# A change to a kernel

A Trainium2 kernel in raw Bass. Each change is traced through the code before it is run; then its result is given, and at the end why.

## The inputs

From the reference program:

~~~python
D_MODEL = 1024
BATCH = 1
SEQ = 256
DEPTH = 2
GRID_W = 64
Q_BLOCK = 128
HEAD_DIM = 64
N_BRANCH = 4
BRANCH_W = 256
MLA_HEADS = 4
MLA_NOPE = 64
MLA_ROPE = 32
MLA_V = 64
MLA_Q_LORA = 192
MLA_KV_LORA = 128
DIL_GROUPS = ((128, 1), (512, 4), (2048, 16))
DIL_N_GROUPS = 3
DIL_HEADS = 4
GQA_Q_HEADS = 4
GQA_KV_HEADS = 2
DIFF_HEADS = 4
DIFF_D = 32
DIFF_V = 64
D_FF = 3584
N_EXPERTS = 8
TOP_K = 2
D_EXPERT = 3584
ROPE_THETA = 10000.0
LN_EPS = 1e-5
RMS_EPS = 1e-6
DIFF_NORM_EPS = 1e-5
DEEPNORM_ALPHA = (2 * DEPTH) ** 0.25
DEEPNORM_BETA = (8 * DEPTH) ** -0.25
IN_SPLITS = (
    MLA_Q_LORA,
    MLA_KV_LORA,
    MLA_ROPE,
    3 * DIL_N_GROUPS * DIL_HEADS * HEAD_DIM,
    GQA_Q_HEADS * HEAD_DIM,
    2 * GQA_KV_HEADS * HEAD_DIM,
    2 * DIFF_HEADS * 2 * DIFF_D,
    DIFF_HEADS * DIFF_V,
    N_BRANCH * D_MODEL,
)
N_IN = sum(IN_SPLITS)
kernel_name = 'hybrid_gated_mixer_encoder'
_drawn_inputs = setup_inputs
def setup_inputs(seed: int = 0) -> dict:
    key = jax.random.key(seed)
    ks = iter(jax.random.split(key, 32))
    L = DEPTH
    n_even = (DEPTH + 1) // 2
    n_odd = DEPTH // 2
    def nrm(shape, scale):
        return jax.random.normal(next(ks), shape, jnp.float32) * scale
    def gain(shape):
        return 1.0 + nrm(shape, 0.02)
    return {
        'x': nrm((BATCH, SEQ, D_MODEL), 1.0),
        'ln_emb_g': gain((D_MODEL,)),
        'ln_emb_b': nrm((D_MODEL,), 0.02),
        'w_in': nrm((L, D_MODEL, N_IN), D_MODEL ** -0.5),
        'b_gate': nrm((L, N_BRANCH, D_MODEL), 0.02),
        'mla_q_norm': gain((L, MLA_Q_LORA)),
        'mla_kv_norm': gain((L, MLA_KV_LORA)),
        'mla_w_uq': nrm((L, MLA_Q_LORA, MLA_HEADS * (MLA_NOPE + MLA_ROPE)), MLA_Q_LORA ** -0.5),
        'mla_w_ukv': nrm((L, MLA_KV_LORA, MLA_HEADS * (MLA_NOPE + MLA_V)), MLA_KV_LORA ** -0.5),
        'gqa_q_norm': gain((L, HEAD_DIM)),
        'gqa_k_norm': gain((L, HEAD_DIM)),
        'diff_lambda': nrm((L, 4, DIFF_D), 0.1),
        'diff_subln': gain((L, DIFF_V)),
        'w_branch': nrm((L, N_BRANCH, BRANCH_W, D_MODEL), BRANCH_W ** -0.5),
        'w_out': nrm((L, D_MODEL, D_MODEL), D_MODEL ** -0.5 * DEEPNORM_BETA),
        'ln1_g': gain((L, D_MODEL)),
        'ln1_b': nrm((L, D_MODEL), 0.02),
        'ffn_w13': nrm((n_even, D_MODEL, 2 * D_FF), D_MODEL ** -0.5),
        'ffn_w2': nrm((n_even, D_FF, D_MODEL), D_FF ** -0.5 * DEEPNORM_BETA),
        'moe_router': nrm((n_odd, D_MODEL, N_EXPERTS), D_MODEL ** -0.5),
        'moe_w13': nrm((n_odd, N_EXPERTS, D_MODEL, 2 * D_EXPERT), D_MODEL ** -0.5),
        'moe_w2': nrm((n_odd, N_EXPERTS, D_EXPERT, D_MODEL), D_EXPERT ** -0.5 * DEEPNORM_BETA),
        'ln2_g': gain((L, D_MODEL)),
        'ln2_b': nrm((L, D_MODEL), 0.02),
    }
def setup_inputs(seed=0):
    import zlib
    import numpy as np
    out = dict(_drawn_inputs(seed))
    spreads = {}
    factors = {'b_gate': 8.0,
     'mla_q_norm': 8.0,
     'mla_kv_norm': 8.0,
     'gqa_q_norm': 8.0,
     'gqa_k_norm': 8.0,
     'diff_subln': 8.0}
    for name, (base, spread) in spreads.items():
        noise = np.random.default_rng([zlib.crc32(name.encode()), seed]).standard_normal(out[name].shape)
        drawn = base * np.exp(spread * noise) if base else spread * noise
        out[name] = jnp.asarray(drawn.astype(out[name].dtype))
    for name, factor in factors.items():
        out[name] = (out[name] * factor).astype(out[name].dtype)
    return out
~~~

## The kernel

This version passes the check below. Parts that the changes do not touch are left out, as marked.

~~~python
import math
from contextlib import ExitStack
import numpy as np
import concourse.bass as bass
from concourse import mybir
F32 = mybir.dt.float32
F32R = mybir.dt.float32r
I32 = mybir.dt.int32
ALU = mybir.AluOpType
ACT = mybir.ActivationFunctionType
AX = mybir.AxisListType
P = 128
D = 1024
S = 256
NT = S // P
DK = D // P
DEPTH = 2
GRID_W = 64
FF = 3584
NE = 8
TOP_K = 2
MAX_ITEMS = NE + 1
NBR = 4
BW = 256
QL, KVL, MR = 192, 128, 32
HD = 64
DIL_GROUPS = ((128, 1), (512, 4), (2048, 16))
ALPHA = (2 * DEPTH) ** 0.25
LN_EPS, RMS_EPS, DIFF_EPS = 1e-5, 1e-6, 1e-5
FAR = 1e30
HALF = P // 2
NOWHERE = 1e6
C_TOK = (0, 352)
C_FEAT = 352
C_DV = 1888
C_DQK = 3168
C_DIFFV = 3680
C_GATE = 3936
CH = 2048
RAW = 6
RAW_MIX = 3
SPL = 3
AHEAD = 2
FB = 512
NB = FF // FB
SLOTS = [(C_DQK, 512, True), (C_DIFFV, 256, False)] + \
        [(C_FEAT + 512 * i, 512, True) for i in range(3)] + \
        [(C_DV, 512, False), (C_DV + 512, 256, False), (C_DV + 768, 512, False), (0, 352, False)]
SLOTS_DIFF, SLOTS_DIL = 2, 7
def expert_order():
    order = []
    for j in range(NB):
        order += [("a", j, 0), ("a", j, 1), ("b", j, 0), ("b", j, 1)]
        if j:
            order += [("w", j - 1, 0), ("w", j - 1, 1)]
    return order + [("w", NB - 1, 0), ("w", NB - 1, 1)]
ORDER = expert_order()
def turned_before(i, one):
    m, j, half = ORDER[i]
    if one:
        return j - 1 if (m, half) == ("b", 0) and j else NB - 1 if (m, j, half) == ("w", NB - 2, 1) else None
    if (m, j, half) == ("a", 1, 1):
        return 0
    if i and ORDER[i - 1][0] == "w" and ORDER[i - 1][2] == 1:
        return ORDER[i - 1][1] + 1
    return None
def take_after(i, one):
    return turned_before(i + 1, one) if i + 1 < len(ORDER) else None
NX = len(ORDER)
N_PROJ = 2 * len(SLOTS)
N_GATE = 5 * NBR
N_OUT = 4
N_MIX = N_PROJ + N_GATE + N_OUT
MIX_WIDTH = [4 * SLOTS[i // 2][1] for i in range(N_PROJ)] + [CH] * (N_GATE + N_OUT)
assert NX % RAW == 0 and N_MIX % RAW == 0 and NX % SPL == 0 and N_MIX % SPL == 0
def mix_base(l):
    return l * (N_MIX + NX)
DENSE_BASE = N_MIX
MOE_BASE = mix_base(1) + N_MIX
def slot_at(i):
    return i % RAW if DENSE_BASE <= i < DENSE_BASE + NX or i >= MOE_BASE else i % RAW_MIX
def loads_at(i):
    return sum(slot_at(q) == slot_at(i) for q in range(i + 1))
LOADS = [sum(slot_at(q) == r for q in range(MOE_BASE)) for r in range(RAW)]
def width_at(i):
    for l in range(DEPTH):
        if mix_base(l) <= i < mix_base(l) + N_MIX:
            return MIX_WIDTH[i - mix_base(l)]
    return CH
BRANCHES = (3, 1, 0, 2)
DIFF, DIL, LATE = range(3)
PARTS = [[("diff", h, t, m) for h in range(4) for t in range(NT) for m in range(2)],
# ... lines 93 to 95 left out
N_UNIT = sum(len(u) for u in PARTS)
def unit_base(l, part):
    return l * N_UNIT + sum(len(PARTS[q]) for q in range(part))
N_PREP = 6
def side_plan():
    plan = {}
    def put(at, pieces):
        for piece in pieces:
            while at >= 2 * N_PROJ and (at - 2 * N_PROJ) % 10 == 9:
                at += 1
            plan.setdefault(divmod(at, 2), []).append(piece)
            at += 1
        return at
# ... lines 109 to 124 left out
SIDE = side_plan()
EVAC = {"dil": (1, 1), "diff": (1, 0), "mla": (0, 1), "gqa": (0, 1)}
EVACS = [(0, 0)]
# ... lines 128 to 130 left out
def scale_of(kind):
    return {"mla": 96 ** -0.5, "gqa": HD ** -0.5}.get(kind, 1.0)
K_ID = 0
K_DIST = 128
K_MC = K_DIST + 4 * 384
K_MS = K_MC + 2 * 32
K_GC = K_MS + 2 * 32
K_GS = K_GC + 2 * 64
K_ALL = K_GS + 2 * 64
R_IOTA = 0
R_TRI = R_IOTA + S
R_ONES = R_TRI + P
R_TIE = R_ONES + P
R_ITEM = R_TIE + 64
R_ALL = R_ITEM + MAX_ITEMS * NE
# ... lines 146 to 165 left out
def router_constants():
    k = np.zeros((P, R_ALL), np.float32)
    p, e = np.arange(P), np.arange(64)
    k[:, R_IOTA:R_IOTA + S] = np.arange(S)[None, :]
    k[:, R_TRI:R_TRI + P] = p[:, None] < p[None, :]
    k[:, R_ONES:R_ONES + P] = 1.0
    k[:, R_TIE:R_TIE + 64] = (e % 8 < e // 8)[None, :]
    k[:, R_ITEM:R_ALL] = (np.arange(MAX_ITEMS * NE) // NE)[None, :]
    return k
def encoder(nc, a):
    with ExitStack() as ctx:
        def sb(name, shape, dt=F32):
            return ctx.enter_context(nc.sbuf_tensor(name, shape, dt))
        def sem(name):
            return ctx.enter_context(nc.semaphore(name))
# ... lines 181 to 196 left out
        work = sb("work", [P, 13760])
        ps = ctx.enter_context(nc.psum_tensor("banks", [P, 8, 512], F32))
        def at(off, n):
            return work[:, off:off + n]
# ... lines 201 to 242 left out
        def table(rows, n, name="i"):
            off = next(places)
            for _ in range(rows * n - 1):
                next(places)
            return at(off, rows * n).rearrange(f"p (r {name}) -> p r {name}", r=rows)
        logit, rank, sel, expo = (table(NT, NE) for _ in range(4))
        slot_gate = table(2 * NT, NE)
        slot, gate = slot_gate[:, 0:NT, :], slot_gate[:, NT:2 * NT, :]
        cmp_a, cmp_b = table(NT, NE * NE), table(NT, NE * NE)
        item_sg = table(2 * NT, MAX_ITEMS)
        item_slot, item_gate = item_sg[:, 0:NT, :], item_sg[:, NT:2 * NT, :]
        item_four = table(2 * NT, MAX_ITEMS * NE).rearrange("p r (m e) -> p r m e", e=NE)
        item_hot, item_tmp = table(MAX_ITEMS, NE), table(MAX_ITEMS, NE)
        item_e, item_k, ends = table(1, MAX_ITEMS)[:, 0, :], table(1, MAX_ITEMS)[:, 0, :], table(1, NE)[:, 0, :]
        tiles_of = table(3, NE)
        r_raw = table(DK, NE)
        logitT = at(1536, S)
        r_split = sb("r_split", [P, DK, 2 * NE], F32R)
        w_uq0, w_uq1 = small[:, 0:384], small[0:64, 384:768]
        w_ukv = small[:, 768:1280]
        g_q, g_kv = small[:, 1280:1472], small[:, 1472:1600]
        g_gqa, g_sub = small[:, 1600:1984], small[:, 1984:2048]
        chunk_loaded = [sem(f"chunk_loaded{i}") for i in range(RAW)]
        hi_done, lo_done = sem("hi_done"), sem("lo_done")
        chunk_used = sem("chunk_used")
        phase_done = sem("phase_done")
        x_loaded, start_loaded, gains_loaded = sem("x_loaded"), sem("start_loaded"), sem("gains_loaded")
        ident_loaded, const_loaded = sem("ident_loaded"), sem("const_loaded")
        params_loaded, bias_loaded = sem("params_loaded"), sem("bias_loaded")
        router_loaded, stored = sem("router_loaded"), sem("stored")
        dve_step = sem("dve_step")
        turned4, turn_hi = sem("turned4"), sem("turn_hi")
        proj_used = [sem("proj_used_act"), sem("proj_used_dve")]
        var_ready, std_ready = sem("var_ready"), sem("std_ready")
        lam_sum, lam_exp = sem("lam_sum"), sem("lam_exp")
        scores, negmax, exps = sem("scores"), sem("negmax"), sem("exps")
        prob_turned, pv_done, out_taken = sem("prob_turned"), sem("pv_done"), sem("out_taken")
        branch_turned, branch_hi, branch_lo = sem("branch_turned"), sem("branch_hi"), sem("branch_lo")
        diff_normed = sem("diff_normed")
        turned_taken = [sem("turned_taken_act"), sem("turned_taken_dve")]
        prep_dve, prep_act, prep_pe = sem("prep_dve"), sem("prep_act"), sem("prep_pe")
        gate_biased, gate_open, branch_used = sem("gate_biased"), sem("gate_open"), sem("branch_used")
        branch_made = sem("branch_made")
        turn_lo, tile_made = sem("turn_lo"), sem("tile_made")
        silu_done, hid_made, hid_turned = sem("silu_done"), sem("hid_made"), sem("hid_turned")
        hidT_hi_done, hidT_lo_done = sem("hidT_hi_done"), sem("hidT_lo_done")
        x_hi_done, x_lo_done = sem("x_hi_done"), sem("x_lo_done")
        y_free, acc_added = sem("y_free"), sem("acc_added")
        picked, gathered, pick_turned, pickT_ready = sem("picked"), sem("gathered"), sem("pick_turned"), sem("pickT_ready")
        scattered = sem("scattered")
        pick_doubled, a_summed = sem("pick_doubled"), sem("a_summed")
        gathered2, x2_hi_done, x2_lo_done = sem("gathered2"), sem("x2_hi_done"), sem("x2_lo_done")
        ln_tile = sem("ln_tile")
        router_hi, router_lo, logits_done = sem("router_hi"), sem("router_lo"), sem("logits_done")
        logits_copied, logits_turned = sem("logits_copied"), sem("logits_turned")
        expo_in, expo_out, sel_done, counted, items_known = sem("expo_in"), sem("expo_out"), sem("sel_done"), sem("counted"), sem("items_known")
        block = ctx.enter_context(nc.Block())
        def bank(i):
            return ps[:, i, :]
        def token_dst(c0, n, t):
            if c0 == 0:
                return cqkv[:, t, :]
            if c0 < C_DV + 768:
                return dilv[:, t, c0 - C_DV:c0 - C_DV + n]
            return gqa[:, t, :] if c0 == C_DV + 768 else diffv[:, t, :]
        def turns_before(l, part, i):
            if part == DIL and i < 2:
                return 4 * l
            return 4 * l + (0, 1, 3 if i >= 11 else 2)[part]
        class Steps:
            def __init__(self, eng, s, base=0):
                self.eng, self.s, self.base, self.n = eng, s, base, 0
            def __call__(self, ins):
                self.n += 1
                ins.then_inc(self.s, 1)
                self.eng.wait_ge(self.s, self.base + self.n)
        class Phases:
            def __init__(self, eng):
                self.eng, self.n = eng, 0
            def __call__(self):
                self.n += 1
                self.eng.drain().then_inc(phase_done, 1)
                self.eng.wait_ge(phase_done, 3 * self.n)
        @block.sync
        def _(sp):
            x = a["x"][0].rearrange("(t p) d -> t p d", p=P)
            for t in range(NT):
                sp.dma_start(h[:, t, :], x[t]).then_inc(x_loaded, 16)
            sp.dma_start(ident, a["consts"][:, K_ID:K_ID + P]).then_inc(ident_loaded, 16)
            sp.dma_start(small[:, 0:D], a["ln_emb_g"].partition_broadcast(P)).then_inc(start_loaded, 16)
            sp.dma_start(small[:, D:2 * D], a["ln_emb_b"].partition_broadcast(P)).then_inc(start_loaded, 16)
            def load(pos, i, src, width, k):
                static = isinstance(pos, int)
                s = slot_at(pos + i) if static else i % RAW
                if not static:
                    sp.wait_ge(lo_done, pos + (i - RAW + 1))
# ... lines 339 to 387 left out
            def expert(pos, w13, w2, chunks=range(NX)):
                for i in chunks:
                    m, j, half = ORDER[i % NX]
                    if m == "w":
                        load(pos, i, w2[:, 4 * j + 2 * half:4 * j + 2 * half + 2, :], CH, 2)
                    else:
                        c0 = j * FB + (FF if m == "b" else 0)
                        load(pos, i, w13[:, 4 * half:4 * half + 4, c0:c0 + FB], CH, 4)
# ... lines 396 to 417 left out
        def _(pe):
            phase = Phases(pe)
            def three(out, l_hi, l_lo, r_hi_, r_lo_, start, stop):
                pe.matmul(out, l_hi, r_hi_, start=start, stop=False, skip_group_check=True)
                pe.matmul(out, l_hi, r_lo_, start=False, stop=False, skip_group_check=True)
                return pe.matmul(out, l_lo, r_hi_, start=False, stop=stop, skip_group_check=True)
            def two(out, packed, r_hi_, r_lo_, start, stop):
                pe.matmul(out, packed, r_hi_, start=start, stop=False, skip_group_check=True)
                return pe.matmul(out, packed, r_lo_, start=False, stop=stop, skip_group_check=True)
            def chunk(pos, i):
                pe.wait_ge(lo_done, pos + (i + 1))
                return w_hi[:, i % SPL, :], w_lo[:, i % SPL, :]
            def turn(src, after):
                for b in range(4):
                    t, half = b // 2, b % 2
                    pe.wait_ge(ln_tile, NT * after + t + 1)
                    for i in range(4):
                        c = (4 * half + i) * P
                        mm = pe.transpose(bank(b)[:, i * P:(i + 1) * P], src[:, t, c:c + P], ident)
                    mm.then_inc(turned4, 1)
            def turn_mixed(l):
                pe.wait_ge(exps, (l + 1) * N_UNIT)
                for b in range(4):
                    c, t = b // 2, b % 2
                    pe.wait_ge(branch_used, 16 * l + 12 + b + 1)
                    for i in range(4):
                        x = c * 512 + i * P
                        mm = pe.transpose(bank(4 + b)[:, i * P:(i + 1) * P], mixed[:, t, x:x + P], ident)
                    mm.then_inc(turned4, 1)
            def side(l, i, half):
                for piece in SIDE.get((i, half), []):
                    if piece[0] == "unit":
                        unit(l, piece[1], piece[2])
                    elif piece[0] == "prep":
                        prepare(l, piece[1])
                    elif piece[0] == "turn":
                        turn_branch(l, piece[1])
# ... lines 455 to 494 left out
            def operands(kind, hd, t, m):
# ... lines 496 to 511 left out
                return [(gT[0:64, hd, q], gT[0:64, 4 + kv, :],
                         [gqa[:, kt, 384 + kv * HD:384 + (kv + 1) * HD] for kt in range(NT)])]
            def unit(l, part, i):
                us, base = PARTS[part], unit_base(l, part)
                turned = i - 2 if 2 <= i < len(us) + 2 else None
                if turned is not None:
                    u, kind = base + turned, us[turned][0]
                    pe.wait_ge(exps, u + 1)
                    for e in range(2):
                        if EVACS[u][e]:
                            pe.wait_ge(turned_taken[e], EVACS[u][e])
                    if turns_before(l, part, i):
                        pe.wait_ge(branch_lo, turns_before(l, part, i))
                    if kind == "dil" and i >= 4:
                        pe.wait_ge(out_taken, base + i - 3)
# ... lines 527 to 530 left out
                if i < len(us):
                    u, kind = base + i, us[i][0]
                    if i == 0:
                        if part == LATE:
                            pe.wait_ge(prep_act, 8 * (l + 1))
                            pe.wait_ge(prep_dve, 5 * (l + 1))
                        else:
                            for e in range(2):
                                pe.wait_ge(proj_used[e], l * len(SLOTS) + (SLOTS_DIFF if part == DIFF else SLOTS_DIL))
                    if part == LATE and i >= 2:
                        pe.wait_ge(exps, u - 1)
                    elif part == DIFF and i >= 2:
                        pe.wait_ge(negmax, u - 1)
                    elif part != LATE and u:
                        pe.wait_ge(negmax, u)
                    for g, (q, k, _v) in enumerate(operands(*us[i])):
# ... lines 547 to 656 left out
            def gather(item, tile, banks, done):
                for r in range(2):
                    for i in range(4):
                        d = (4 * r + i) * P
                        for t in range(NT):
                            mm = pe.matmul(bank(banks + r)[:, i * P:(i + 1) * P], h[:, t, d:d + P],
                                           pick[:, t, tile * P:(tile + 1) * P], start=(t == 0), stop=(t == 1))
                    mm.then_inc(done, 1)
            def turn_picks(tiles, b):
                for i in range(tiles):
                    for t in range(NT):
                        mm = pe.transpose(bank(b)[:, (2 * i + t) * P:(2 * i + t + 1) * P],
                                          pick_g[:, t, i * P:(i + 1) * P], ident)
                mm.then_inc(pick_turned, 1)
            def expert(pos, g, tiles, item=None, packed=False):
# ... lines 672 to 679 left out
                for i, (m, j, half) in enumerate(ORDER):
                    jt = turned_before(i, one)
                    if jt is not None:
                        pe.wait_ge(hid_made, g * NB + (jt + 1))
                        for t in range(tiles):
                            rows = HALF if packed and t else P
                            for q in range(4):
                                mm = pe.transpose(bank(7 if one else 2 + t)[:, q * P:q * P + rows],
# ... lines 688 to 698 left out
                    if m in "ab":
                        if one and j >= 2 and half == 0:
                            pe.wait_ge(hid_made, g * NB + (j - 1))
                        if not one and j and half == 0:
                            if m == "a":
                                pe.wait_ge(silu_done, g * NB + j)
                            else:
                                pe.wait_ge(hidT_lo_done, g * NB + j)
                        for t in range(tiles):
                            b = (j % 2 if one else t) + (2 if m == "b" else 0)
# ... lines 709 to 716 left out
                    else:
                        if half == 0:
                            pe.wait_ge(hidT_lo_done, g * NB + (j + 1))
                        for t in range(tiles):
                            for kk in range(2):
                                for c in range(2):
                                    w = slice(kk * D + c * 512, kk * D + (c + 1) * 512)
                                    o = j % 2 if one else t
                                    out, k = bank(4 + 2 * t + c), 2 * half + kk
                                    first, last = (j, half, kk) == (0, 0, 0), (j, half, kk) == (NB - 1, 1, 1)
                                    if packed and t:
                                        mm = two(out, hidT_hi[o][:, k, :], hi[:, w], lo[:, w], first, last)
# ... lines 729 to 765 left out
            def mixer(l):
                turn(h, 2 * l)
                phase()
                project(l)
                gates(l)
                turn_mixed(l)
                output(l)
                turn(h, 2 * l + 1)
                phase()
# ... lines 775 to 796 left out
        def _(act):
            phase = Phases(act)
            def split(pos, i, width=CH):
                q = i % SPL
                if isinstance(pos, int):
                    s = slot_at(pos + i)
                    act.wait_ge(chunk_loaded[s], 16 * loads_at(pos + i))
                else:
                    s = i % RAW
                    act.wait_ge(chunk_loaded[s], item_loads[0] + 16 * (LOADS[s] + i // RAW + 1))
                if not (isinstance(pos, int) and pos + i < SPL):
                    act.wait_ge(chunk_used, pos + (i - SPL + 1))
                act.activation(w_hi[:, q, 0:width], raw[:, s, 0:width], ACT.Copy).then_inc(hi_done, 1)
            item_loads = [0]
            def take_turned(n, dst_hi, first=0):
                for b in range(4):
                    t, half = (b % 2, b // 2) if first else (b // 2, b % 2)
                    act.wait_ge(turned4, 4 * n + b + 1)
                    act.activation(dst_hi[:, 4 * half:4 * half + 4, t * P:(t + 1) * P],
                                   bank(first + b).rearrange("p (k t) -> p k t", k=4), ACT.Copy).then_inc(turn_hi, 1)
            def load_gains(g, b):
                act.dma_start(small[:, 0:D], g.partition_broadcast(P)).then_inc(gains_loaded, 16)
                act.dma_start(small[:, D:2 * D], b.partition_broadcast(P)).then_inc(gains_loaded, 16)
            def norm_std(n):
                act.activation(stat[:, 94:95], ident[:, 0:1], ACT.Sqrt)
                act.wait_ge(var_ready, n + 1)
                act.activation(stat[:, 16:32], stat[:, 0:16], ACT.Sqrt).then_inc(std_ready, 1)
            def ahead(i):
                split(0, i + AHEAD, width_at(i + AHEAD))
# ... lines 826 to 843 left out
            def project(l):
                base = mix_base(l)
                for s, (c0, n, feat) in enumerate(SLOTS):
                    for half in range(2):
# ... lines 848 to 859 left out
                        side(l, 2 * s + half, 1)
            def unit(l, part, i):
                us, base = PARTS[part], unit_base(l, part)
                if i < len(us):
                    u, kind = base + i, us[i][0]
                    n = 3 * S if kind == "dil" else S
                    act.wait_ge(negmax, u + 1)
                    if part == LATE and i >= 3:
                        act.wait_ge(prob_turned, u - 2)
                    src = bank(4 + i % 2)[:, 0:n] if part == LATE else prob[:, i % 3, 0:n]
                    act.activation(prob[:, i % 3, 0:n], src, ACT.Exp, bias=stat[:, 32 + i % 2:33 + i % 2],
                                   scale=scale_of(kind), accum_out=stat[:, 36 + i % 4:37 + i % 4]).then_inc(exps, 1)
# ... lines 872 to 919 left out
            def load_bias(l, q):
                act.dma_start(gate_bias, a["b_gate"][l][BRANCHES[q]].partition_broadcast(P)).then_inc(bias_loaded, 16)
            def output(l):
                for q in range(N_OUT):
                    ahead(mix_base(l) + N_PROJ + N_GATE + q)
            def take_x(item, tile, banks, at_, ready, slots=P):
                for r in range(2):
                    act.wait_ge(at_, 2 * item + (r + 1))
                    act.activation(xT_hi[:, 4 * r:4 * r + 4, tile * P:tile * P + slots],
                                   bank(banks + r).rearrange("p (k s) -> p k s", k=4)[:, :, 0:slots], ACT.Copy).then_inc(ready, 1)
            def expert(pos, g, tiles, item=None, packed=False):
# ... lines 931 to 933 left out
                if moe and not one:
                    take_x(item, 1, 6, gathered2, x2_hi_done, HALF if packed else P)
                    act.wait_ge(pick_turned, item + 1)
                    act.activation(pick_gT, bank(3).rearrange("p (i t) -> p i t", i=2), ACT.Copy).then_inc(pickT_ready, 1)
                for i, (m, j, half) in enumerate(ORDER):
# ... lines 939 to 942 left out
                    if (m, half) == ("a", 1):
                        act.wait_ge(chunk_used, pos + (i + 1))
                        if j:
                            act.wait_ge(hid_made, g * NB + j)
                        for t in range(tiles):
                            if packed and t:
                                act.wait_ge(a_summed, item * NB + (j + 1))
                                last = act.activation(silu[0:HALF, t, :], silu[0:HALF, t, :], ACT.Silu)
                            else:
                                last = act.activation(silu[:, t, :], bank(j % 2 if one else t), ACT.Silu)
                        last.then_inc(silu_done, 1)
                    jt = take_after(i, one)
                    if jt is not None:
                        act.wait_ge(hid_turned, g * NB + (jt + 1))
                        for t in range(tiles):
                            n = HALF if packed and t else P
                            src = bank(7 if one else 2 + t).rearrange("p (k s) -> p k s", k=4)
                            last = act.activation(hidT_hi[jt % 2 if one else t][:, :, 0:n], src[:, :, 0:n], ACT.Copy)
# ... lines 961 to 970 left out
            def route():
                act.wait_ge(logits_done, 1)
                act.activation(logitT[0:2 * NE, :], bank(0)[0:2 * NE, 0:S], ACT.Copy).then_inc(logits_copied, 1)
                act.wait_ge(expo_in, 1)
                for t in range(NT):
                    act.activation(expo[:, t, :], logit[:, t, :], ACT.Exp, bias=stat[:, 40 + t:41 + t]).then_inc(expo_out, 1)
# ... lines 977 to 1023 left out
        def _(dve):
            phase = Phases(dve)
            step = Steps(dve, dve_step)
            def split(pos, i, width=CH):
                s, q = slot_at(pos + i) if isinstance(pos, int) else i % RAW, i % SPL
                dve.wait_ge(hi_done, pos + (i + 1))
                dve.tensor_tensor(w_lo[:, q, 0:width], raw[:, s, 0:width], w_hi[:, q, 0:width].bitcast(F32),
                                  ALU.subtract).then_inc(lo_done, 1)
            def ahead(i):
                split(0, i + AHEAD, width_at(i + AHEAD))
            def take_turned(n, dst_hi, dst_lo, first=0):
                for b in range(4):
                    t, half = (b % 2, b // 2) if first else (b // 2, b % 2)
                    x = (slice(None), slice(4 * half, 4 * half + 4), slice(t * P, (t + 1) * P))
                    dve.wait_ge(turn_hi, 4 * n + b + 1)
                    dve.tensor_tensor(dst_lo[x], bank(first + b).rearrange("p (k t) -> p k t", k=4),
                                      dst_hi[x].bitcast(F32), ALU.subtract).then_inc(turn_lo, 1)
            def std(n):
                dve.wait_ge(std_ready, n + 1)
                r, v = stat[:, 16:32], stat[:, 0:16]
                step(dve.reciprocal(r, r))
                step(dve.tensor_tensor(v, v, r, ALU.mult))
                step(dve.tensor_tensor(v, v, r, ALU.mult))
                step(dve.tensor_scalar(v, v, -0.5, 1.5, ALU.mult, ALU.add))
                step(dve.tensor_tensor(r, r, v, ALU.mult))
# ... lines 1049 to 1104 left out
            def diff_lambda(l):
                init = 0.8 - 0.6 * math.exp(-0.3 * l)
                dve.wait_ge(params_loaded, 16 * N_PARAM * (l + 1))
                lp = lamp[:, :, :].rearrange("p (m w) d -> p m w d", w=2)
                prod = gate_pr[:, 0, 0:64].rearrange("p (m d) -> p m d", m=2)
                step(dve.tensor_tensor(prod, lp[:, :, 0, :], lp[:, :, 1, :], ALU.mult))
                dve.tensor_reduce(stat[:, 48:50], prod, AX.X, ALU.add).then_inc(lam_sum, 1)
                dve.wait_ge(lam_exp, l + 1)
                step(dve.tensor_tensor(stat[:, 52:53], stat[:, 51:52], stat[:, 50:51], ALU.subtract))
                step(dve.tensor_scalar(stat[:, 52:53], stat[:, 52:53], -init, None, ALU.add))
            def unit(l, part, i):
                us, base = PARTS[part], unit_base(l, part)
                if i < len(us):
                    u = base + i
# ... lines 1119 to 1123 left out
                    if i >= 3:
                        dve.wait_ge(prob_turned, u - 2)
                    if part != LATE:
                        for g in range(3 if kind == "dil" else 1):
                            slope = 2.0 ** (-8.0 * (4 * g + hd + 1) / 12) if kind == "dil" else 2.0 ** (-8.0 * (hd + 1) / 4)
# ... lines 1129 to 1152 left out
                if i >= 3:
# ... lines 1154 to 1165 left out
                    else:
                        step(dve.tensor_scalar(dst, o, r, None, ALU.mult))
                    dve.engine_nop().then_inc(out_taken, 1)
            def prep_var(l):
                for e in range(2):
                    dve.wait_ge(proj_used[e], (l + 1) * len(SLOTS))
                step(dve.memset(stat[:, 0:16], 1.0))
                step(dve.tensor_tensor(sq_c, cqkv[:, :, 0:QL + KVL], cqkv[:, :, 0:QL + KVL], ALU.mult))
                dve.tensor_reduce(stat[:, 0:2], sq_c[:, :, 0:QL], AX.X, ALU.add)
                dve.tensor_reduce(stat[:, 2:4], sq_c[:, :, QL:QL + KVL], AX.X, ALU.add)
                step(dve.tensor_tensor(gn, gqa[:, :, 0:384], gqa[:, :, 0:384], ALU.mult))
                step(dve.tensor_reduce(stat[:, 4:16], gn.rearrange("p t (h d) -> p (t h) d", d=HD), AX.X, ALU.add))
                dve.tensor_scalar(stat[:, 0:2], stat[:, 0:2], 1.0 / QL, RMS_EPS, ALU.mult, ALU.add)
                dve.tensor_scalar(stat[:, 2:4], stat[:, 2:4], 1.0 / KVL, RMS_EPS, ALU.mult, ALU.add)
                dve.tensor_scalar(stat[:, 4:16], stat[:, 4:16], 1.0 / HD, RMS_EPS, ALU.mult, ALU.add).then_inc(var_ready, 1)
# ... lines 1181 to 1236 left out
            def diff_var(l):
                sq = prob[:, 0, 0:512].rearrange("p (t n) -> p t n", t=NT)
                yd = y[:, :, 3 * BW:4 * BW]
                step(dve.memset(stat[:, 0:16], 1.0))
                step(dve.tensor_tensor(sq, yd, yd, ALU.mult))
                step(dve.tensor_reduce(stat[:, 0:8], sq.rearrange("p t (h d) -> p (t h) d", d=HD), AX.X, ALU.add))
                dve.tensor_scalar(stat[:, 0:8], stat[:, 0:8], 1.0 / HD, DIFF_EPS, ALU.mult, ALU.add).then_inc(var_ready, 1)
            def diff_norm(l):
                init = 0.8 - 0.6 * math.exp(-0.3 * l)
                std(VAR_PREP[l])
                for t in range(NT):
                    yt = y[:, t, 3 * BW:4 * BW].rearrange("p (h d) -> p h d", d=HD)
                    rs = stat[:, 16 + 4 * t:20 + 4 * t].unsqueeze(2).to_broadcast([P, 4, HD])
                    step(dve.tensor_tensor(yt, yt, rs, ALU.mult))
                    step(dve.tensor_tensor(yt, yt, g_sub.unsqueeze(1).to_broadcast([P, 4, HD]), ALU.mult))
                    last = dve.tensor_scalar(yt, yt, 1.0 - init, None, ALU.mult)
                last.then_inc(diff_normed, 1)
# ... lines 1254 to 1269 left out
                for i in range(N_GATE):
                    if i % 5 == 4:
                        take_branch(l, i // 5, 0)
                    side(l, N_PROJ + i, 0)
                    ahead(base + N_PROJ + i)
                    q, c = i // 5, (i % 5) // 2
                    if i % 5 in (1, 3):
                        dve.wait_ge(chunk_used, base + N_PROJ + i + 1)
                        dve.wait_ge(bias_loaded, 16 * (NBR * l + q + 1))
                        for t in range(NT):
                            dve.tensor_tensor(gate_sb[:, 2 * c + t, :], bank(2 * c + t),
                                              gate_bias[:, c * 512:(c + 1) * 512], ALU.add).then_inc(gate_biased, 1)
                    if i % 5 == 4:
                        take_branch(l, q, 1)
                    side(l, N_PROJ + i, 1)
            def output(l):
                for q in range(N_OUT):
                    ahead(mix_base(l) + N_PROJ + N_GATE + q)
            def make_picks(item):
                for t in range(NT):
                    s_i = item_slot[:, t, bass.ds(item, 1)]
                    dve.tensor_scalar(pick[:, t, :], iota, s_i, None, ALU.is_equal)
                    last = dve.tensor_scalar(pick_g[:, t, :], iota, s_i, item_gate[:, t, bass.ds(item, 1)],
                                             ALU.is_equal, ALU.mult)
                last.then_inc(picked, 1)
            def take_x(item, tile, banks, at_, ready, packed=False):
                n, t0 = HALF if packed else P, tile * P
                for r in range(2):
                    k = slice(4 * r, 4 * r + 4)
                    lo = xT_hi[:, k, t0 + HALF:t0 + P] if packed else xT_lo[:, k, t0:t0 + P]
                    dve.wait_ge(at_, 2 * item + (r + 1))
                    dve.tensor_tensor(lo, bank(banks + r).rearrange("p (k s) -> p k s", k=4)[:, :, 0:n],
                                      xT_hi[:, k, t0:t0 + n].bitcast(F32), ALU.subtract).then_inc(ready, 1)
            def expert(pos, g, tiles, item=None, packed=False):
                one, moe = tiles == 1, item is not None
                if moe and one:
                    dve.engine_nop().then_inc(x2_lo_done, 2)
                if moe and packed:
                    for t in range(NT):
                        last = dve.tensor_copy(pick_g[:, t, P + HALF:2 * P], pick_g[:, t, P:P + HALF])
                    last.then_inc(pick_doubled, 1)
                elif moe:
                    dve.engine_nop().then_inc(pick_doubled, 1)
                    dve.engine_nop().then_inc(a_summed, NB)
                if moe and not one:
                    take_x(item, 1, 6, x2_hi_done, x2_lo_done, packed)
                for i, (m, j, half) in enumerate(ORDER):
                    if moe:
                        split(pos, i + AHEAD)
                    else:
                        ahead(pos + i)
                    if packed and (m, half) == ("a", 1):
                        dve.wait_ge(chunk_used, pos + (i + 1))
                        part = silu[0:HALF, 1, :]
                        step(dve.tensor_copy(part, bank(1)[HALF:P, :]))
                        dve.tensor_tensor(part, part, bank(1)[0:HALF, :], ALU.add).then_inc(a_summed, 1)
                    if (m, half) == ("b", 1):
                        dve.wait_ge(chunk_used, pos + (i + 1))
                        dve.wait_ge(silu_done, g * NB + (j + 1))
                        for t in range(tiles):
                            if packed and t:
                                part = hid[0:HALF, t, :]
                                step(dve.tensor_copy(part, bank(3)[HALF:P, :]))
                                step(dve.tensor_tensor(part, part, bank(3)[0:HALF, :], ALU.add))
                                last = dve.tensor_tensor(part, part, silu[0:HALF, t, :], ALU.mult)
                            else:
                                last = dve.tensor_tensor(hid[:, t, :], silu[:, t, :], bank(2 + (j % 2 if one else t)), ALU.mult)
                        last.then_inc(hid_made, 1)
                    jt = take_after(i, one)
                    if jt is not None:
                        dve.wait_ge(hidT_hi_done, g * NB + (jt + 1))
                        for t in range(tiles):
                            o = jt % 2 if one else t
                            n = HALF if packed and t else P
                            lo = hidT_hi[o][:, :, HALF:P] if packed and t else hidT_lo[o]
                            src = bank(7 if one else 2 + t).rearrange("p (k s) -> p k s", k=4)
                            last = dve.tensor_tensor(lo, src[:, :, 0:n], hidT_hi[o][:, :, 0:n].bitcast(F32), ALU.subtract)
                        last.then_inc(hidT_lo_done, 1)
                    if moe and (m, j, half) == ("w", 2, 1):
                        dve.wait_ge(pick_turned, item + 1)
                        make_picks(item + 1)
                if moe:
                    dve.wait_ge(chunk_used, pos + NX)
                    for t in range(tiles):
                        last = dve.tensor_copy(y_exp[:, t, 512:1024], bank(5 + 2 * t))
                    last.then_inc(y_free, 1)
                    take_x(item + 1, 0, 0, x_hi_done, x_lo_done)
                    for t in range(NT):
                        for c in range(2):
                            x = acc[:, t, c * 512:(c + 1) * 512]
                            dve.wait_ge(scattered, 4 * item + (2 * t + c + 1))
                            dve.tensor_tensor(x, x, bank(2 + 2 * t + c), ALU.add).then_inc(acc_added, 1)
            def route():
                dve.wait_ge(logits_turned, 1)
                parts = bank(1)[:, 0:4 * NE].rearrange("p (t w e) -> p t w e", t=NT, w=2)
                step(dve.tensor_copy(logit, parts[:, :, 0, :]))
                step(dve.tensor_tensor(logit, logit, parts[:, :, 1, :], ALU.add))
                step(dve.tensor_reduce(stat[:, 40:42], logit, AX.X, ALU.max, negate=True))
                dve.engine_nop().then_inc(expo_in, 1)
                all3 = [P, NT, NE, NE]
                this, other = logit.unsqueeze(3).to_broadcast(all3), logit.unsqueeze(2).to_broadcast(all3)
                tie = route_k[:, R_TIE:R_TIE + 64].unsqueeze(1).to_broadcast([P, NT, NE * NE])
                step(dve.tensor_tensor(cmp_a.rearrange("p t (e f) -> p t e f", e=NE), other, this, ALU.is_gt))
                step(dve.tensor_tensor(cmp_b.rearrange("p t (e f) -> p t e f", e=NE), other, this, ALU.is_equal))
                step(dve.tensor_tensor(cmp_b, cmp_b, tie, ALU.mult))
                step(dve.tensor_tensor(cmp_a, cmp_a, cmp_b, ALU.add))
                step(dve.tensor_reduce(rank, cmp_a.rearrange("p t (e f) -> p t e f", e=NE), AX.X, ALU.add))
                dve.tensor_scalar(sel, rank, 2.0, None, ALU.is_lt).then_inc(sel_done, 1)
                dve.wait_ge(sel_done, 1)
                dve.wait_ge(expo_out, 2)
                step(dve.tensor_tensor(expo, expo, sel, ALU.mult))
                step(dve.tensor_reduce(stat[:, 42:44], expo, AX.X, ALU.add))
                step(dve.reciprocal(stat[:, 42:44], stat[:, 42:44]))
                step(dve.tensor_tensor(gate, expo, stat[:, 42:44].unsqueeze(2).to_broadcast([P, NT, NE]), ALU.mult))
                step(dve.tensor_scalar(slot, sel, -NOWHERE, NOWHERE, ALU.mult, ALU.add))
                dve.wait_ge(counted, 1)
                for t in range(NT):
                    step(dve.tensor_tensor(slot[:, t, :], slot[:, t, :], bank(2 + t)[:, 0:NE], ALU.add))
                step(dve.tensor_scalar(tiles_of[:, 0, :], bank(4)[:, 0:NE], 0.0, None, ALU.is_gt))
                step(dve.memset(tiles_of[:, 0, 0:1], 1.0))
                step(dve.tensor_scalar(tiles_of[:, 1, :], bank(4)[:, 0:NE], float(P), None, ALU.is_gt))
                step(dve.tensor_scalar(tiles_of[:, 2, :], bank(4)[:, 0:NE], float(P + HALF), None, ALU.is_gt))
                step(dve.tensor_tensor(tiles_of[:, 1, :], tiles_of[:, 1, :], tiles_of[:, 2, :], ALU.add))
                step(dve.tensor_copy(ends, tiles_of[:, 0, :]))
                for e in range(1, NE):
                    step(dve.tensor_tensor(ends[:, e:e + 1], ends[:, e - 1:e], ends[:, e:e + 1], ALU.add))
                number = route_k[:, R_ITEM:R_ALL].rearrange("p (i e) -> p i e", e=NE)
                step(dve.tensor_tensor(item_tmp, ends.unsqueeze(1).to_broadcast([P, MAX_ITEMS, NE]), number, ALU.is_le))
                step(dve.tensor_reduce(item_e, item_tmp, AX.X, ALU.add))
                step(dve.tensor_tensor(item_hot, item_e.unsqueeze(2).to_broadcast([P, MAX_ITEMS, NE]),
                                       route_k[:, R_ITEM:R_ITEM + NE * NE:NE].unsqueeze(1).to_broadcast([P, MAX_ITEMS, NE]),
                                       ALU.is_equal))
                four = [P, 2 * NT, MAX_ITEMS, NE]
                step(dve.tensor_tensor(item_four, item_hot.unsqueeze(1).to_broadcast(four),
                                       slot_gate.unsqueeze(2).to_broadcast(four), ALU.mult))
                step(dve.tensor_reduce(item_sg, item_four, AX.X, ALU.add))
                step(dve.tensor_tensor(item_tmp, item_hot, tiles_of[:, 1, :].unsqueeze(1).to_broadcast([P, MAX_ITEMS, NE]),
                                       ALU.mult))
                step(dve.tensor_reduce(item_k, item_tmp, AX.X, ALU.add))
                step(dve.tensor_copy(item_kind[0:1, :], item_k[0:1, :]))
                step(dve.tensor_scalar(item_expert[0:1, :], item_e[0:1, :], float(NE - 1), None, ALU.min))
                dve.tensor_copy(n_items[0:1, 0:1], ends[0:1, NE - 1:NE]).then_inc(items_known, 1)
            def residual(t, made, used, banks):
                if banks is not None and t == 0:
                    dve.wait_ge(tile_made, made)
                if banks is not None and t == 1:
                    dve.wait_ge(chunk_used, used)
                for c in range(2):
                    w = slice(c * 512, (c + 1) * 512)
                    src = acc[:, t, w] if banks is None else bank(banks + 2 * t + c)
                    last = dve.scalar_tensor_tensor(h[:, t, w], h[:, t, w], ALPHA, src, ALU.mult, ALU.add)
                step(last)
            def mixer(l):
                take_turned(3 * l, actT_hi, actT_lo)
                phase()
                if l == 0:
                    split(0, 1)
                    dve.wait_ge(const_loaded, 16)
                project(l)
                gates(l)
                take_turned(3 * l + 1, actT_hi, actT_lo, 4)
                if l == DEPTH - 1:
                    dve.wait_ge(router_hi, 1)
                    dve.tensor_tensor(r_split[:, :, NE:2 * NE], r_raw, r_split[:, :, 0:NE].bitcast(F32),
                                      ALU.subtract).then_inc(router_lo, 1)
                    step(dve.memset(acc, 0.0))
# ... lines 1436 to 1439 left out
                phase()
            dve.engine_nop().then_inc(acc_added, 1)
            dve.wait_ge(x_loaded, 16 * NT)
            layernorm(0, 0)
# ... lines 1444 to 1465 left out
N_PARAM = 13
VAR_PREP = [1, 5]
INS = ["x", "ln_emb_g", "ln_emb_b", "w_in", "b_gate", "mla_q_norm", "mla_kv_norm", "mla_w_uq", "mla_w_ukv",
       "gqa_q_norm", "gqa_k_norm", "diff_lambda", "diff_subln", "w_branch", "w_out", "ln1_g", "ln1_b",
       "ffn_w13", "ffn_w2", "moe_router", "moe_w13", "moe_w2", "ln2_g", "ln2_b"]
def kernel(**inputs):
# ... lines 1472 to 1478 left out
    for name in INS + list(tables):
        v = tables[name] if name in tables else _np.ascontiguousarray(inputs[name])
        arrays[f"in_{name}"] = v
        args[name] = nc.dram_tensor(f"in_{name}", v.shape, _mybir.dt.from_np(v.dtype), kind="ExternalInput").ap()
    args["out"] = nc.dram_tensor("out_h", (1, S, D), _mybir.dt.from_np(_np.dtype("float32")), kind="ExternalOutput").ap()
# ... lines 1484 to 1487 left out
~~~

## The check

Each version is built for the chip and then run in the instruction-level simulator with its race detector on. The run must end, and the outputs must be finite and agree with the reference within bounds. A version can fail by a data race, a semaphore race, a deadlock, NaN or inf, wrong values, a read of memory that it has not written, or a refusal by the build. The simulator fills memory that was never written with NaN and refuses most reads of bytes that still belong to an earlier tile.

## Change 1, to the kernel above

~~~diff
--- before.py
+++ after.py
@@ -1387,8 +1387,8 @@
                     step(dve.tensor_tensor(slot[:, t, :], slot[:, t, :], bank(2 + t)[:, 0:NE], ALU.add))
                 step(dve.tensor_scalar(tiles_of[:, 0, :], bank(4)[:, 0:NE], 0.0, None, ALU.is_gt))
                 step(dve.memset(tiles_of[:, 0, 0:1], 1.0))
-                step(dve.tensor_scalar(tiles_of[:, 1, :], bank(4)[:, 0:NE], float(P), None, ALU.is_gt))
-                step(dve.tensor_scalar(tiles_of[:, 2, :], bank(4)[:, 0:NE], float(P + HALF), None, ALU.is_gt))
+                step(dve.tensor_scalar(tiles_of[:, 1, :], bank(4)[:, 0:NE], 52.0, None, ALU.is_gt))
+                step(dve.tensor_scalar(tiles_of[:, 2, :], bank(4)[:, 0:NE], 80.0, None, ALU.is_gt))
                 step(dve.tensor_tensor(tiles_of[:, 1, :], tiles_of[:, 1, :], tiles_of[:, 2, :], ALU.add))
                 step(dve.tensor_copy(ends, tiles_of[:, 0, :]))
                 for e in range(1, NE):
~~~

### Trace

1. The diff has one hunk, in DVE `route()`. Two `tensor_scalar` lines change their immediates. `tiles_of[:, 1, :]` now tests the counts in `bank(4)[:, 0:NE]` against 52.0 instead of 128.0. `tiles_of[:, 2, :]` tests them against 80.0 instead of 192.0. No buffer, shape, bank, semaphore or instruction count changes.

2. Operand legality: each line still has one PSUM input, fp32 immediates and an SBUF output, as the neighbouring line with 0.0 has. Counts are small integers, exact in fp32. Closed.

3. What the values mean. The sum `tiles_of[:, 1, :] + tiles_of[:, 2, :]` goes through `item_tmp` and `item_k` to `item_kind`. Kind 0 is one tile of 128 slots. Kind 1 is a full tile plus a packed half (`n = HALF`), 192 slots. Kind 2 is two full tiles, 256 slots. The dispatch lines are left out, but the old thresholds P and P + HALF fit only this reading.

4. Is any expert given too few slots? Count 52 gives kind 0 (128 slots). Count 53 gives 0+1 = kind 1 (192). Count 80 gives kind 1. Count 81 gives kind 2 (256). Count 129, 192 or 256 also gives kind 2. Every count has at least as many slots as before, and no kind exceeds 2.

5. Does the item list grow? `ends` starts from `tiles_of[:, 0, :]`, which keeps `0.0`, with expert 0 forced to 1. Items stay at most 8, below `MAX_ITEMS` = 9. `item_slot` and `item_gate` come from `item_hot`, unaffected by kind. The order of `step` calls is also unchanged.

6. Mean load is 256*2/8 = 64, so kinds 1 and 2 will now run often, with a second tile nearly or wholly empty. What do empty slots hold? `make_picks` compares all of `iota` (256 columns) with the slot. A slot near 1e6 or below 128 leaves columns 128..255 at 0. The gather then gives zeros, silu(0)*0 = 0, and the scatter adds 0. Nothing is unwritten or non-finite.

7. Packed input: ACT writes `xT_hi[..., 128:192]` with slots = 64, and DVE writes the low part into `xT_hi[:, k, t0 + HALF:t0 + P]`, columns 192..255. The halves are disjoint, and DVE waits on `x2_hi_done` before each. A packed product has high rows 0..63 and low rows 64..127.

8. Packed sums, j=0: DVE waits `chunk_used` pos+2, copies `bank(1)[HALF:P, :]` to `silu[0:HALF, 1, :]`, steps, then adds `bank(1)[0:HALF, :]`. Each instruction has only one PSUM input. ACT waits `a_summed` at item*NB + 1, then applies Silu. At j=3 the target is item*7+4, and at j=6 it is item*7+7. An unpacked item adds `NB` = 7 through the nop, so a mixture of kinds leaves equal totals.

9. Other semaphores across kinds: a one-tile item adds 2 to `x2_lo_done`; the packed and full items add one per r, also 2. `pick_doubled` gains 1 in every kind. `hid_made` gains one per j in each kind, as the increment sits on the last tile's instruction. These balance. The step base inside runtime branches lies in left-out lines.

10. Packed hidden, j=3: `hid[0:HALF, 1, :]` is copied from bank 3, stepped, added, stepped and multiplied by `silu[0:HALF, 1, :]`, whose two SBUF inputs start at partition 0. Transposes then yield 64 columns; ACT writes `hidT_hi[1][:, :, 0:64]`, and DVE fills 64..127. The PE's `two` reads all 128, after `hidT_lo_done`.

11. Packed output: banks 6 and 7 hold high rows above low rows. DVE copies `pick_g[:, t, P:P + HALF]` to columns 192..255, so the turned gate rows repeat and the scatter adds both halves. With `pick_g` zero there the addition is 0; for a real slot it is the right sum.

12. Could bank use race between kinds? Two-tile items use banks 0..3 for a and b, 4..7 for output. The tail takes `bank(5 + 2 * t)` after `chunk_used` pos+NX, then adds banks 2..5 after `scattered`. PE's waits for the tail are left out; the printed waits name the right producers and show no gap.

13. Weighing: the thresholds choose more generous routes that compute the same sums. The riskiest access is the packed low half of `xT_hi`, closed by the `x2_hi_done` wait and disjoint columns. The remaining doubt is a latent fault in a left-out part of the two-tile branches. The forecast is that it passes.

Verdict before the run: it passes the check (chance of passing: 88 in 100).

### Result

The version failed with a data race.

~~~text
RaceCondition: Single-core race (core 0)
READ(work) without proper synchronization with prior op WRITE(work) which is DVE instruction #1176, but this READ is only synchronized with DVE instructions through #1173.
Prior Instruction I-13789 : DVE TensorCopy wait:S[chunk_used]>=R[DVE_tmp_13786] out=[dt.float32@work_set+10432:[[13760, 64], [1, 512]]] in=[dt.float32@banks_set+262656:[[4096, 64], [1, 512]]]  update:S[dve_step]++1
Current Instruction I-13791 : DVE TensorTensor wait:S[dve_step]>=441 out=[dt.float32@work_set+10432:[[13760, 64], [1, 512]]] in=[dt.float32@work_set+10432:[[13760, 64], [1, 512]], dt.float32@banks_set+512:[[4096, 64], [1, 512]]] op=AluOpType.add  update:S[a_summed]++1
~~~

## Trying a fix

The message says I-13789 copies `bank(1)[HALF:P, :]` into `silu[0:HALF, 1, :]`. I-13791 reads it after only `dve_step` >= 441, an immediate, while the `chunk_used` wait uses a register. That wait did not cover DVE #1176. `Steps` fixes its target when the code is built, but each packed item adds 7*(1+2) = 21 to `dve_step` at run time. A second packed item therefore likely finds 441 already passed. The lines with 52.0 and 80.0 set this off: counts 53..80 now take the packed route, formerly 129..192. The repair here is a target that follows `item`, with equal totals in every kind. A separate semaphore does both and keeps `dve_step` static. Both hidden sums from bank 3 have the same slip and are mended too.

~~~diff
--- before.py
+++ after.py
@@ -272,4 +272,5 @@
         router_loaded, stored = sem("router_loaded"), sem("stored")
         dve_step = sem("dve_step")
+        fold_step = sem("fold_step")
         turned4, turn_hi = sem("turned4"), sem("turn_hi")
         proj_used = [sem("proj_used_act"), sem("proj_used_dve")]
@@ -1305,4 +1306,7 @@
                 if moe and one:
                     dve.engine_nop().then_inc(x2_lo_done, 2)
+                def fold(ins, k):
+                    ins.then_inc(fold_step, 1)
+                    dve.wait_ge(fold_step, item * (3 * NB) + k)
                 if moe and packed:
                     for t in range(NT):
@@ -1312,4 +1316,5 @@
                     dve.engine_nop().then_inc(pick_doubled, 1)
                     dve.engine_nop().then_inc(a_summed, NB)
+                    dve.engine_nop().then_inc(fold_step, 3 * NB)
                 if moe and not one:
                     take_x(item, 1, 6, x2_hi_done, x2_lo_done, packed)
@@ -1322,5 +1327,5 @@
                         dve.wait_ge(chunk_used, pos + (i + 1))
                         part = silu[0:HALF, 1, :]
-                        step(dve.tensor_copy(part, bank(1)[HALF:P, :]))
+                        fold(dve.tensor_copy(part, bank(1)[HALF:P, :]), 3 * j + 1)
                         dve.tensor_tensor(part, part, bank(1)[0:HALF, :], ALU.add).then_inc(a_summed, 1)
                     if (m, half) == ("b", 1):
@@ -1330,6 +1335,6 @@
                             if packed and t:
                                 part = hid[0:HALF, t, :]
-                                step(dve.tensor_copy(part, bank(3)[HALF:P, :]))
-                                step(dve.tensor_tensor(part, part, bank(3)[0:HALF, :], ALU.add))
+                                fold(dve.tensor_copy(part, bank(3)[HALF:P, :]), 3 * j + 2)
+                                fold(dve.tensor_tensor(part, part, bank(3)[0:HALF, :], ALU.add), 3 * j + 3)
                                 last = dve.tensor_tensor(part, part, silu[0:HALF, t, :], ALU.mult)
                             else:
~~~

Each item adds 21 to `fold_step`: three per j when packed, one increment of 21 otherwise. The targets item*21 + 3j + 1, 2 and 3 are therefore exact in any mixture of kinds, and at most 168. The new risks are one more semaphore, and a left-out line that expects the packed steps in `dve_step`. A second fault in the two-tile routes may also be hidden. These weigh less than the exact counts, so it should pass. Chance of passing: 82 in 100.

The patched version passed the check.

The run confirms that the target with `item` removes the reported race, with every line of the change kept. The patch cures the fault, though the patched version was not run on a chip. It gives up no overlap beyond the order that the sums need. "Both hidden sums from bank 3" is inexact: each j has one such sum, with two step waits, and no run tested those edits alone.

## Why change 1 failed

The rule comes from the code: `Steps.__call__` waits for the fixed number `self.base + self.n`, counted when Python builds the program, while a body built with a runtime `item` may execute more than once. On a second execution its waits hold only if their targets include the increments of the earlier executions (following that item with equal totals in every kind does this) or the count starts afresh each time.

Before the change these lines were probably protected by rarity. The original likely ran at most one packed item on these inputs. The expert counts, the dispatch lines and the number of the item that failed are not printed.

The Trainium skill's VectorE page says the DRAIN does not protect a same-engine read-after-write. Its held model, however, delays the reported add, because its PSUM input starts in quadrant 0 after the copy's in quadrant 2. The final `hid` multiply is not held, so harm on a chip stays unclear (not run).

The trace in hindsight. Step 8 went wrong: "copies `bank(1)[HALF:P, :]` to `silu[0:HALF, 1, :]`, steps, then adds". It took a step for a working wait without computing its target on a second packed item. Step 10 made the same assumption for `hid`.

Step 9 balanced the other semaphores and then set `dve_step` aside with "The step base inside runtime branches lies in left-out lines". The printed class and `step = Steps(dve, dve_step)` already suggest a fixed target for each built instruction, and the waits of `take_x` and on `a_summed` beside it use `item` in theirs. That contrast shows the fault. Step 5's "The order of `step` calls is also unchanged" holds for building; the number of times they execute changes.

Step 6 correctly saw that kinds 1 and 2 would run often, but followed this only into the data. Step 12 looked for a gap between kinds only in bank use, and its "the printed waits name the right producers and show no gap" is false of the `dve_step` waits between the packed sums. Step 13 named the `xT_hi` half as riskiest, although its wait carries `item`, and placed the remaining doubt in "a left-out part of the two-tile branches", while the faulty `step` calls are in the printed lines of `expert`.

To carry over. When a change makes a runtime-selected body run more often, recompute each semaphore target inside it for the second execution. A target counted while the program is built, as `Steps` does, is already met then if the first execution's increments are still in the semaphore. Make the target follow the item number, with equal totals in every kind, or start the count afresh each time.
